# A change to a kernel

A Trainium2 kernel in raw Bass. Each change is traced through the code before it is run; then its result is given, and at the end why.

## The inputs

From the reference program:

~~~python
D_MODEL = 1024
BATCH = 1
SEQ = 256
DEPTH = 2
DEC_BATCH = 8
DEC_SEQ = 4
PAST_LEN = 256
PAGE_SIZE = 128
HEAD_DIM = 64
N_HEADS_A = D_MODEL // HEAD_DIM
MOBA_BLOCK = 256
MOBA_TOPK = 3
MOBA_QCHUNK = 128
DIL_GROUPS = ((128, 1), (512, 4), (2048, 16))
N_GROUPS_B = len(DIL_GROUPS)
N_HEADS_B = D_MODEL // (2 * HEAD_DIM)
W_MAX = max(w for w, _ in DIL_GROUPS)
ROT_DIM = HEAD_DIM // 4
ROPE_THETA = 500000.0
ATTN_SCALE = HEAD_DIM ** -0.5
D_FF = 2816
N_EXPERTS = 8
TOP_K = 2
D_FF_EXPERT = 3584
MOE_BLOCK = 128
N_A_LAYERS = DEPTH // 2
N_B_LAYERS = DEPTH - N_A_LAYERS
N_DENSE = (DEPTH + 1) // 2
N_MOE = DEPTH // 2
RMS_EPS = 1e-6
kernel_name = 'yoco_moba_dilated_moe_step'
~~~

The reference program's inputs, by name, type and shape:

~~~text
x_prompt: float32 [1, 256, 1024]
x_sample: float32 [8, 4, 1024]
cache_a_k: float32 [1, 20, 128, 16, 64]
cache_a_v: float32 [1, 20, 128, 16, 64]
cache_b_k: float32 [8, 256, 8, 64]
cache_b_v: float32 [8, 256, 8, 64]
page_table: int32 [8, 2]
norm_attn_a: float32 [1, 1024]
w_qkv_a: float32 [1, 1024, 3072]
qnorm_a: float32 [1, 64]
knorm_a: float32 [1, 64]
w_o_a: float32 [1, 1024, 1024]
norm_kv_b: float32 [1024]
w_kv_b: float32 [1024, 1024]
knorm_b: float32 [64]
norm_attn_b: float32 [1, 1024]
w_q_b: float32 [1, 1024, 1536]
qnorm_b: float32 [1, 64]
w_o_b: float32 [1, 512, 1024]
norm_ffn: float32 [2, 1024]
w_gu_dense: float32 [1, 1024, 5632]
w_down_dense: float32 [1, 2816, 1024]
w_router: float32 [1, 1024, 8]
w_gu_moe: float32 [1, 8, 1024, 7168]
w_down_moe: float32 [1, 8, 3584, 1024]
~~~

## The kernel

This version passes the check below. Parts that the changes do not touch are left out, as marked.

~~~python
import concourse.bass as bass
from concourse import mybir
from contextlib import ExitStack
F32 = mybir.dt.float32
F32R = mybir.dt.float32r
I32 = mybir.dt.int32
ALU = mybir.AluOpType
ACT = mybir.ActivationFunctionType
AXX = mybir.AxisListType.X
AXXY = mybir.AxisListType.XY
P = 128
D = 1024
KD = D // P
SEQ = 256
NSEQ, QLEN = 8, 4
NSAMP = NSEQ * QLEN
# ... lines 17 to 20 left out
DH = 64
HA, HB, GB = 16, 8, 3
FF = 2816
KF = FF // P
NE = 8
# ... lines 26 to 30 left out
TB = [(0, P), (P, P), (2 * P, NSAMP)]
# ... lines 32 to 37 left out
CAP, NG = 96, 3
HALF_W = (512, 384)
# ... lines 40 to 44 left out
EXP_AT = [sum(EXP_SIZE[:q]) for q in range(PER + 1)]
OVER = 5
CONST = {}
# ... lines 48 to 54 stand in the diff
NCONST = _at
MASK_A = 384 + 2 * NSAMP
# ... lines 57 to 59 left out
P_, S_ = "p", "s"
PARTNER = [*range(8, 16), *range(0, 8), *range(16, 32)]
UNITS_A = [(P_, 0), (S_, 0), (P_, 1), (S_, 1), (P_, 2), (S_, 2), (P_, 3), (P_, 4), (P_, 5), (S_, 3), (P_, 6), (P_, 7)]
UNITS_B = [(P_, 0), (S_, 0), (P_, 1), (S_, 1), (P_, 2), (P_, 3)]
# ... lines 64 to 69 left out
def build_program(nc, io):
    ctx = ExitStack()
    with ctx:
# ... lines 73 to 75 left out
        def sem(name):
            if name not in named:
                named[name] = ctx.enter_context(nc.semaphore(name))
            return named[name]
# ... lines 80 to 84 left out
        cst = sb("cst", [P, NCONST])
        xT = sb("xT", [P, KD, T])
        sb("region", [P, REGION // 4])
        base = nc.sbuf_base - REGION
        def at(name, off, shape, dt=F32):
            size = 4
            for s in shape[1:]:
                size *= s
            assert off + size <= REGION, name
            return nc.alloc_sbuf_tensor_at(name, shape, dt, offset=base + off)
        def con(name, rows=P):
            a, b = CONST[name]
            return cst[0:rows, a:b]
        hh = at("hh", 30720, [P, KD, T], F32R)
        hl = at("hl", 39936, [P, KD, T], F32R)
        sq = at("sq", 49152, [P, KD, T])
        hn = at("hn", 58368, [P, KD, T])
# ... lines 102 to 112 left out
        def attention(tag, nh, ng, nmask, off):
# ... lines 114 to 132 left out
            b["kring"], b["vring"] = len(b["keys"]), len(b["vraw"])
            b["qrow"] = b["nj"] * 32
# ... lines 135 to 154 stand in the diff
        A["gained"], B["gained"] = [hn[:, 4 + i] for i in range(4)], [hn[:, i] for i in range(4)]
        A["z0"], B["z0"] = 0, 2 * (A["nj"] // 4)
        A["group_landed"], B["group_landed"] = 128, 256
        A["pieces"], A["nrot"], A["nv"] = 0, 16, 8
        B["pieces"], B["nrot"], B["nv"] = QKV_P + WO_P + GU_P + DN_P, 16, 4
        A["score_banks"], A["pt_banks"], A["pv_banks"], A["s_bank"] = (0, 1, 7, 5), (2,), (3, 4), 6
        B["score_banks"], B["pt_banks"], B["pv_banks"], B["s_bank"] = (0, 1, 2, 5, 7), (3,), (4,), 6
        V_BANKS = (4, 6)
# ... lines 163 to 170 left out
        def pt_bank(b, k):
            return ps[b["pt_banks"][k % len(b["pt_banks"])]]
# ... lines 173 to 188 left out
        xtok = at("xtok", 0, [P, 3, D])
# ... lines 190 to 193 left out
        xg = at("xg", 64512, [P, NG, 32 * KD])
        out_rows = at("out_rows", 70656, [P, NG, 256])
        htok = at("htok", 12288, [P, 3, D])
        mixed = [at("mixed0", 12288, [P, 3, D]), at("mixed1", 24576, [P, 3, D])]
        zeros = at("zeros", 92928, [P, NG, 256])
        am = at("am", 78848, [P, NG, 512])
        pm = at("pm", 86016, [P, 3, P])
        xgs = at("xgs", 89088, [P, D])
        out_toks = at("out_toks", 73728, [P, D])
        rw = sb("rw", [P, KD, NE])
# ... lines 204 to 211 stand in the diff
        rowf = at("rowf", 93184, [P, 4, 3])
        rowi = at("rowi", 93312, [P, 4, 3], I32)
        mst = at("mst", 95264, [P, 3, 8])
# ... lines 215 to 227 left out
        psum = ctx.enter_context(nc.psum_tensor("psum", [P, 8, 512], F32))
        ps = [psum[:, i, :] for i in range(8)]
        def cols(w, lo, n):
            return w[:, lo:lo + n].rearrange("(k p) n -> p k n", p=P)
        W = []
# ... lines 233 to 268 left out
        def tile_count(tiles, m):
            p0, per, tiles0 = tiles
            if m % per == per - 1:
                return p0 + m // per + 1
# ... lines 273 to 279 stand in the diff
            return KD * NORMS[tag] + k + 1
# ... lines 281 to 331 left out
                eng.wait_ge(sem(f"finished_{tg}"), b["nrot"])
# ... lines 333 to 343 left out
        def _(eng):
            eng.dma_start(cst[:, G0:NCONST], io["const"][:, G0:NCONST]).then_inc(sem("gains_loaded"), 16)
            eng.dma_start(xT[:, 0:KD // 2, :], io["xT"][:, 0:KD // 2, :]).then_inc(sem("x_loaded"), 16)
            eng.dma_start(xT[:, KD // 2:KD, :], io["xT"][:, KD // 2:KD, :]).then_inc(sem("x_rest"), 16)
            eng.dma_start(cst[:, F0:F0 + P], io["const"][:, F0:F0 + P]).then_inc(sem("sum_loaded"), 16)
# ... lines 349 to 351 left out
                eng.dma_start(cst[:, lo:hi], io["const"][:, lo:hi]).then_inc(sem("const_loaded"), 16)
            for p in range(2, RAW):
                load_piece(eng, p, W[p])
            eng.dma_start(A["mask"][:, :], io["mask_a"]).then_inc(sem("mask_loaded_a"), 16)
# ... lines 356 to 385 left out
            eng.wait_ge(sem("normed_b"), B["nv"])
# ... lines 387 to 396 left out
            def expert_loads(n, e, e_next, h_next, last=False):
                for q in range(RING, PER if last else PER + RING):
                    eng.wait_ge(pieces_used, PER * n + PRE + q - RING + 1)
                    expert_load(n, q, e if q < PER else e_next)
                    if q == RING + 2:
                        eng.wait_ge(sem("out_copied"), n + 1)
                        eng.dma_start(block_rows(o_rows, n), out_toks[0:CAP, :])\
# ... lines 404 to 410 stand in the diff
            for n in range(NE - 2):
                expert_loads(n, n, n + 1, n + 1)
            eng.wait_ge(sem("route_ready"), 3)
# ... lines 414 to 424 left out
            for i in range(6):
                c, half = i // 2, i % 2
                t0, w = TB[c]
# ... lines 428 to 432 left out
        def _(eng):
# ... lines 434 to 443 left out
            def sine(b, r):
                eng.wait_ge(sem(f"shuffled_{b['tag']}"), r + 1)
                nc.gpsimd.tensor_tensor(sq[:, 5 + r % 3], sq[:, 5 + r % 3], con("sin"), ALU.mult).then_inc(sem(f"waved_{b['tag']}"), 1)
            def store_keys(b, out):
                k0 = 8 if b is A else 0
                for half in range(2):
                    lo, hi = b["nj"] // 2 * half, b["nj"] // 2 * (half + 1)
                    eng.wait_ge(sem(f"finished_{b['tag']}"), k0 + hi)
                    eng.dma_start(out[P * lo:P * hi, :].rearrange("(j p) t -> p j t", p=P), b["kT"][:, lo:hi, :])\
# ... lines 453 to 460 stand in the diff
                eng.dma_start(out[SEQ:T, :], b["vtok"][0:NSAMP, 2, :]).then_inc(sem(f"v_stored_{b['tag']}"), 16)
            def value_load(b, n):
                tg, slot = b["tag"], n % b["vring"]
                z, groups = n // 4, b["nj"] // 4
                seq, lo = 4 * (z // groups) + n % 4, 512 * (z % groups)
                loaded = sem(f"vraw_loaded{z}")
                if n >= b["vring"]:
                    eng.wait_ge(sem(f"spv_done_{tg}"), n - b["vring"] + 1)
# ... lines 469 to 477 left out
            eng.wait_ge(sem("const_loaded"), 32)
# ... lines 479 to 484 left out
                value_load(A, n)
# ... lines 486 to 493 stand in the diff
            def norm_add(tag, before):
                for k in range(1, KD):
                    if k == 1:
                        eng.wait_ge(sem("norm_squared"), norm_count(tag, 0) - POOL_SQ)
                    else:
                        eng.wait_ge(sem("norm_added"), before + k - 1)
                    eng.wait_ge(sem("norm_squared"), norm_count(tag, k) - POOL_SQ)
                    nc.gpsimd.tensor_tensor(sq[:, 0], sq[:, 0], sq[:, k], ALU.add).then_inc(sem("norm_added"), 1)
# ... lines 502 to 513 left out
            eng.dma_start(B["mask"][:, :], io["mask_b"]).then_inc(sem("mask_loaded_b"), 16)
# ... lines 515 to 519 left out
            eng.wait_ge(sem("gained_b"), B["nrot"])
# ... lines 521 to 524 left out
            eng.wait_ge(sem("qblk_b"), 2)
# ... lines 526 to 535 stand in the diff
            def add_groups(k):
# ... lines 537 to 555 left out
                        value_load(B, n)
# ... lines 557 to 567 stand in the diff
                w = TB[c][1]
                for i in range(2):
                    nc.gpsimd.indirect_dma_start(h_flat, bass.IndirectOffsetOnAxis(ap=rowi[0:w, i, c:c + 1], axis=0),
                                                 htok[0:w, c, :], None).then_inc(sem("rows_moved"), 16)
# ... lines 572 to 581 left out
        def _(eng):
# ... lines 583 to 592 left out
                    eng.wait_ge(sem("norm_squared"), k - POOL_SQ + 1)
# ... lines 594 to 597 left out
                eng.wait_ge(sem("norm_added"), added)
# ... lines 599 to 609 left out
                eng.wait_ge(sem("const_loaded"), 32)
# ... lines 611 to 666 left out
                    ins = nc.tensor.transpose(ps[V_BANKS[v % 2]][0:n, t0:t0 + P], b["vT"][:, v, t0:t0 + n], con("ident"))
                ins.then_inc(sem(f"vtok_turned_{tg}"), 1)
            def attend(b):
# ... lines 670 to 677 left out
                            eng.wait_ge(sem(f"normed_{tg}"), b["nv"] - 3 + (bank - nt) % 4)
                        else:
                            eng.wait_ge(sem(f"finished_{tg}"), b["nrot"])
# ... lines 681 to 685 left out
                    eng.wait_ge(sem(f"finished_{tg}"), b["nrot"] - nj + j + 1)
# ... lines 687 to 705 left out
                                ins = nc.tensor.matmul(ps[score_bank(b, k, g)][32 * c:32 * c + 32, 0:T].rearrange("p (b n) -> p b n", n=32), b["qblk"][:, at_:at_ + 32],
                                                       b["keys"][(4 * z + s) % b["kring"]][:, :, c, :], start=s == 0, stop=s == 3)
# ... lines 708 to 717 left out
                        eng.wait_ge(sem(f"normed_{tg}"), b["nv"])
# ... lines 719 to 724 left out
                        nc.tensor.transpose(bank[:, c * P:(c + 1) * P], p[:, c * P:(c + 1) * P], con("ident"))
                    w = P if kind == P_ else NSAMP
                    nc.tensor.transpose(bank[0:w, 2 * P:3 * P], p[:, 2 * P:2 * P + w], con("ident")).then_inc(sem(f"pt_turned_{tg}"), 1)
# ... lines 728 to 730 left out
                        eng.wait_ge(sem(f"normed_{tg}"), b["nv"])
# ... lines 732 to 738 left out
                            ins = nc.tensor.matmul(pv_out(b, j)[64 * i:64 * i + 64, t0:t0 + n], b["vtok"][:, c, h * DH:(h + 1) * DH],
                                                   b["pt"][:, h % 4, 2 * P * c:2 * P * c + n], start=c == 0, stop=c == 1)
                            if c == 1:
                                ins.then_inc(sem(f"pv_done_{tg}"), 1)
                def sample_values(k, z):
                    j0 = 4 * z % nj
                    eng.wait_ge(sem(f"pt_copied_{tg}"), k + 1)
                    if z >= 1:
# ... lines 747 to 769 stand in the diff
                if ng > 1:
# ... lines 771 to 802 left out
            def residual(p0, tiles, tag, b, early=False):
# ... lines 804 to 806 left out
                for m in range(2) if early else range(KD):
# ... lines 808 to 821 left out
                    if not early:
# ... lines 823 to 830 stand in the diff
            attend(A)
# ... lines 832 to 872 left out
                    ins.then_inc(pieces_used, 1)
# ... lines 874 to 919 stand in the diff
                for c, (t0, w) in enumerate(TB):
                    if c == 2:
                        eng.wait_ge(sem("y_added"), 2)
                    for r in range(NG):
# ... lines 924 to 928 left out
            def one_hot_turn(r):
                if r == 0:
                    eng.wait_ge(sem("one_hot"), 2)
                if r == 2:
                    eng.wait_ge(sem("pmt_copied"), 1)
# ... lines 934 to 948 stand in the diff
                eng.wait_ge(exp_loaded[q % RING], 16 * (PER // RING) * n + 16 * (before + q // RING + 1))
            def gate_or_up(n, q):
                half, part, k = q // 16, q // 8 % 2, q % 8
                wd = HALF_W[half]
                take_expert(n, q)
                for r in range(NG):
                    for j in range(4):
                        ins = nc.tensor.matmul(ps[NG * part + r][32 * j:32 * j + 32, 0:wd], xg[:, r, 32 * k:32 * k + 32],
# ... lines 957 to 963 stand in the diff
                for q in range(8, EXP_GU):
                    if q == 8:
                        eng.wait_ge(sem("x_rows"), 6)
                    if q == 16:
                        eng.wait_ge(sem("silu_done"), 6 * n + NG)
                    if q == 24:
                        eng.wait_ge(sem("gated_up"), 6 * n + NG)
# ... lines 971 to 978 left out
                for dq in range(EXP_DN):
                    q = EXP_GU + dq
                    take_expert(n, q)
                    if dq == 0:
                        eng.wait_ge(sem("act_ready"), 6 * n + NG)
                        eng.wait_ge(sem("out_copied"), n + 1)
                        if last:
                            eng.wait_ge(sem("pmt_copied"), NG)
                    for k in range(DN_CHUNKS[dq]):
                        if kk == 16:
                            eng.wait_ge(sem("act_ready"), 6 * n + 2 * NG)
                        for r in range(NG):
                            for j in range(4):
                                ins = nc.tensor.matmul(ps[6 + r // 2][32 * j:32 * j + 32, 256 * (r % 2):256 * (r % 2) + 256], act[:, r, 32 * kk:32 * kk + 32],
                                                       wexp[:, q % RING, k * D + 256 * j:k * D + 256 * j + 256],
# ... lines 994 to 1004 stand in the diff
            eng.wait_ge(sem("route_ready"), 3)
# ... lines 1006 to 1016 left out
        def _(eng):
            eng.wait_ge(sem("gains_loaded"), 16)
            done = [0]
            def split_upto(p):
                while done[0] <= min(p, PRE - 1):
                    src = W[done[0]]
# ... lines 1023 to 1026 left out
                nc.scalar.activation(sq[:, k], xT[:, k], ACT.Square).then_inc(sem("norm_squared"), 1)
# ... lines 1028 to 1053 left out
            def copy_values(b, v):
# ... lines 1055 to 1058 left out
                bank = ps[V_BANKS[v % 2]]
# ... lines 1060 to 1062 left out
            def attend(b):
                tg, nj, ng = b["tag"], b["nj"], b["ng"]
                def copy_probs(k, kind, u):
                    eng.wait_ge(sem(f"pt_turned_{tg}"), k + 1)
# ... lines 1067 to 1082 stand in the diff
                    p = b["p"][:, k % b["ps"]]
                    s0 = score_bank(b, k, 0)
                    src = psum[:, s0:s0 + 1, :] if ng == 1 else p
                    if kind == P_:
                        eng.wait_ge(sem(f"maxed_{tg}"), u + 1)
                        st = b["st"][:, u % 4]
                        for i, (lo, hi) in enumerate(((0, P), (P, 384))):
                            nc.scalar.activation(p[:, :, lo:hi], src[:, :, lo:hi], ACT.Exp, bias=st[:, 8 + i:9 + i],
                                                 accum_out=st[:, 12 + i:13 + i]).then_inc(sem(f"exped_{tg}"), 1)
                    else:
                        eng.wait_ge(sem(f"smaxed_{tg}"), u + 1)
                        st = b["sst"][:, u % 2]
                        nc.scalar.activation(p[:, :, 0:T], src[:, :, 0:T], ACT.Exp, bias=st[:, 4:5], accum_out=st[:, 6:7])                            .then_inc(sem(f"exped_{tg}"), 1)
                def normalise(k, u):
                    st, p = b["st"][:, u % 4], b["p"][:, k % b["ps"], 0]
                    eng.wait_ge(sem(f"groups_added_{tg}"), u + 1)
                    eng.wait_ge(sem(f"totals_{tg}"), u + 1)
                    nc.scalar.activation(p[:, 0:P], p[:, 0:P], ACT.Copy, scale=st[:, 16:17])
# ... lines 1101 to 1107 stand in the diff
                    nc.scalar.activation(b["ohi"][:, j0:j0 + 4, t0:t0 + 16].rearrange("p j (s q) -> p j s q", q=QLEN),
                                         ps[b["s_bank"]][:, 0:64].rearrange("p (s j q) -> p j s q", s=4, j=4), ACT.Copy).then_inc(sem("so_high"), 1)
                def output_high(j):
                    eng.wait_ge(sem(f"pv_done_{tg}"), 2 * j + 2)
                    nc.scalar.activation(b["ohi"][:, j, 0:SEQ], pv_out(b, j), ACT.Copy).then_inc(sem(f"o_copied_{tg}"), 1)
# ... lines 1113 to 1201 left out
            for k in range(KD):
                norm_hi("g_attn_b", k, hh2)
# ... lines 1204 to 1206 left out
            attend(B)
# ... lines 1208 to 1234 stand in the diff
                    .then_inc(sem(tag), 1)
            def expert(n, last=False):
                def silu(half, r):
                    wd = HALF_W[half]
                    eng.wait_ge(pieces_used, PER * n + PRE + 16 * half + 8)
                    if half == 1:
                        eng.wait_ge(sem("gated_up"), 6 * n + r + 1)
                    nc.scalar.activation(sg[:, r, 0:wd], ps[r][:, 0:wd], ACT.Silu).then_inc(sem("silu_done"), 1)
# ... lines 1243 to 1251 left out
                for r in range(NG):
                    silu(0, r)
                if last:
                    for r in range(NG):
                        eng.wait_ge(sem("one_hot_turned"), r + 1)
# ... lines 1257 to 1266 stand in the diff
            over = eng.value_load(tab[0:1, T_N:T_N + 1], min_val=0, max_val=OVER)
# ... lines 1268 to 1280 left out
        def _(eng):
# ... lines 1282 to 1284 left out
            def split_upto(p):
                while done[0] <= min(p, PRE - 1):
                    src = W[done[0]]
# ... lines 1288 to 1314 left out
                        V.tensor_tensor(b["vT"][:, m - nrot], ps[m % 4][:, 0:T], b["rs"][:, 0], ALU.mult).then_inc(sem(f"normed_{tg}"), 1)
# ... lines 1316 to 1347 left out
                        eng.wait_ge(sem(f"pt_turned_{tg}"), k - b["ps"] + 1)
# ... lines 1349 to 1353 left out
                            ins = V.tensor_tensor_reduce(out=out, in0=at_, in1=b["mask"][:, 384 * g + lo:384 * g + hi], scale=1.0,
                                                         scalar=-3.0e38, op0=ALU.add, op1=ALU.max, accum_out=st[:, ng * i + g:ng * i + g + 1])
# ... lines 1356 to 1374 left out
                        V.tensor_tensor(bank[:, PAST:T], bank[:, PAST:T], b["mask"][:, 384 + NSAMP * gr:384 + NSAMP * (gr + 1)], ALU.add)\
# ... lines 1376 to 1380 left out
                            eng.wait_ge(sem(f"pt_turned_{tg}"), k - b["ps"] + 1)
# ... lines 1382 to 1461 left out
            eng.wait_ge(sem("const_loaded"), 32)
# ... lines 1463 to 1510 left out
            g1 = CONST["g_ffn1"][0]
            chain(V.memset(rwg[:, :, :], 0.0))
            V.tensor_tensor(rwg[:, :, 0:NE], rw[:, :, :], cst[:, g1:g1 + KD].unsqueeze(2).to_broadcast([P, KD, NE]), ALU.mult).then_inc(sem("router_scaled"), 1)
# ... lines 1514 to 1516 left out
            V.memset(sel[:, :, :], 0.0)
            chain(V.memset(mst[:, :, :], 1.0))
            V.memset(mst[:, :, 0], 0.0).then_inc(sem("mst_ready"), 1)
# ... lines 1520 to 1526 stand in the diff
                return mst[:, :, col:col + 1].to_broadcast([P, 3, NE])
            iota = con("expert").rearrange("p (c e) -> p c e", e=NE)
            def first_max(src, top, onehot):
                chain(V.tensor_reduce(mst[:, :, top], s3(src), AXX, ALU.max))
                chain(V.tensor_tensor(s3(2), s3(src), bc(top), ALU.is_ge))
# ... lines 1532 to 1538 left out
            eng.wait_ge(sem("column_ready"), 1)
# ... lines 1540 to 1546 left out
            eng.wait_ge(sem("placed"), 1)
# ... lines 1548 to 1554 left out
                ins.then_inc(sem("one_hot"), 1)
# ... lines 1556 to 1561 left out
                ins.then_inc(sem("one_hot"), 1)
# ... lines 1563 to 1568 left out
            def add_rows(i):
                c, half = i // 2, i % 2
                w = TB[c][1]
                if i == 0:
                    eng.wait_ge(sem("route_ready"), 4)
                eng.wait_ge(sem("scattered"), c + 1)
                y = xtok[0:w, c, 512 * half:512 * half + 512].rearrange("p (j d) -> p j d", j=2)
                src = psum[0:w, 4 * (c % 2) + 2 * half:4 * (c % 2) + 2 * half + 2, 0:256]
                V.scalar_tensor_tensor(out=y, in0=src, scalar=gslot[0:w, c, NE - 1:NE], in1=y, op0=ALU.mult, op1=ALU.add)\
                    .then_inc(sem("y_added"), 1)
            one_hot(0)
            chain(V.tensor_tensor(mst[:, :, 3], mst[:, :, 6], mst[:, :, 5], ALU.subtract))
            V.tensor_tensor(mst[:, :, 3], mst[:, :, 3], mst[:, :, 2], ALU.mult).then_inc(sem("mst_ready"), 1)
# ... lines 1582 to 1592 stand in the diff
            j0 = CONST["slots"][0]
            eng.wait_ge(sem("route_ready"), 1)
            chain(V.tensor_tensor_scan(ov(2), ov(1), ov(0), 0.0, ALU.mult, ALU.add))
            starts = ov(2).rearrange("p (e b) -> p e b", b=2)[:, :, 0]
            V.scalar_tensor_tensor(out=ovf[:, 3, 0:NE], in0=starts, scalar=float(CAP), in1=con("extra"), op0=ALU.mult, op1=ALU.add)
# ... lines 1598 to 1606 left out
            V.tensor_copy(rowi.rearrange("p k c -> p (k c)"), rowf.rearrange("p k c -> p (k c)")).then_inc(sem("route_ready"), 1)
# ... lines 1608 to 1619 left out
            V.tensor_copy(tab[:, :], tabf[:, :]).then_inc(sem("route_ready"), 1)
            eng.wait_ge(sem("column_ready"), 2)
# ... lines 1622 to 1626 left out
            V.tensor_tensor(gslot[:, :, :], s3(2), s3(3), ALU.add).then_inc(sem("route_ready"), 1)
            def expert(n, first=False, last=False):
# ... lines 1629 to 1641 left out
                for half in range(2):
                    if half == 1 and last:
                        eng.wait_ge(sem("rows_moved"), 192)
                        eng.wait_ge(sem("x_rows"), 6)
                        eng.wait_ge(sem("route_ready"), 4)
# ... lines 1647 to 1650 left out
                    for r in range(NG):
                        turn(half, r)
                if not last:
                    eng.wait_ge(pieces_used, PER * n + PRE + EXP_GU)
                    eng.wait_ge(sem("xg_loaded"), 16 * n + 16)
                    for r in range(NG):
# ... lines 1657 to 1662 stand in the diff
            over = eng.value_load(tab[0:1, T_N:T_N + 1], min_val=0, max_val=OVER)
# ... lines 1664 to 1675 left out
def constants():
    import numpy as np
    c = np.zeros((P, NCONST), np.float32)
    def put(name, a):
        lo, hi = CONST[name]
# ... lines 1681 to 1687 left out
    half = DH // 8
# ... lines 1689 to 1719 left out
        new = np.arange(NSAMP)[None, :]
# ... lines 1721 to 1734 left out
    return tuple(np.where(m, 0.0, NEG).astype(np.float32) for m in (ma, mb))
# ... lines 1736 to 1743 left out
    at = np.cumsum([0] + DN_CHUNKS)
    parts += [chunks[:, at[i]:at[i + 1]].transpose(0, 2, 1, 3) for i in range(EXP_DN)]
    return np.concatenate([a.reshape(NE, -1) for a in parts], axis=1)
def kernel(x_prompt, x_sample, cache_a_k, cache_a_v, cache_b_k, cache_b_v, page_table,
# ... lines 1748 to 1754 left out
    x = np.concatenate([np.asarray(x_prompt).reshape(SEQ, D), np.asarray(x_sample).reshape(NSAMP, D)], axis=0)
    const = constants()
    for name, v in (("g_attn_a", norm_attn_a), ("g_ffn0", norm_ffn[0]), ("g_kv", norm_kv_b), ("g_attn_b", norm_attn_b),
# ... lines 1758 to 1763 stand in the diff
    mask_a, mask_b = masks()
    arrays = dict(
        xT=np.ascontiguousarray(x.reshape(T, KD, P).transpose(2, 1, 0)), const=const, mask_a=mask_a, mask_b=mask_b,
        cache_a_k=np.asarray(cache_a_k).reshape(NPHYS, 4, 32, 2, 4, P).transpose(3, 0, 5, 1, 4, 2).reshape(2, NPHYS, P, 4 * PAGE), cache_a_v=np.asarray(cache_a_v).reshape(1, NPHYS, PAGE, HA * DH),
        cache_b_k=np.asarray(cache_b_k).reshape(NSEQ, 8, 32, 4, P).transpose(0, 4, 1, 3, 2).reshape(NSEQ, P, 4 * PAST), cache_b_v=np.asarray(cache_b_v).reshape(NSEQ, PAST, HB * DH),
# ... lines 1769 to 1784 left out
~~~

## The check

Each version is built for the chip and then run in the instruction-level simulator with its race detector on. The run must end, and the outputs must be finite and agree with the reference within bounds. A version can fail by a data race, a semaphore race, a deadlock, NaN or inf, wrong values, a read of memory that it has not written, or a refusal by the build. The simulator fills memory that was never written with NaN and refuses most reads of bytes that still belong to an earlier tile.

## Change 1, to the kernel above

~~~diff
--- before.py
+++ after.py
@@ -48,7 +48,7 @@
 _at = 0
 for _name, _n in (("ident", P), ("headsum", 32), ("headspread", P), ("featsum", P), ("cos", T), ("sin", T), ("before", P),
                   ("ones", P), ("slots", P), ("expert", NE * 3), ("over", 2 * NE * 2), ("row0", 3 * NE), ("extra", NE), ("fold", NE),
-                  ("g_attn_a", KD), ("g_ffn0", KD), ("g_kv", KD), ("g_attn_b", KD), ("g_ffn1", KD),
+                  ("g_attn_a", KD), ("g_ffn0", KD), ("g_kv", KD), ("g_attn_b", KD), ("g_ffn1", KD), ("g_slots", KD),
                   ("qn_a", 1), ("kn_a", 1), ("qn_b", 1), ("kn_b", 1), ("eps", 1)):
     CONST[_name] = (_at, _at + _n)
     _at += _n
@@ -135,20 +135,19 @@
             b["qblk"] = at(f"qblk_{tag}", off["qblk"], [P, ng * 4 * b["qrow"] + 32])
             b["p"] = at(f"p_{tag}", off["p"], [P, b["ps"], ng, 384])
             b["pt"] = nc.alloc_sbuf_tensor_at(f"pt_{tag}", [P, 4, 384], F32, offset=wlo_base + 4 * PIECE * off["pt"])
-            b["sblk"] = at(f"sblk_{tag}", off["sblk"], [P, 4 * 264])
-            b["spn"] = at(f"spn_{tag}", off["spn"], [P, P])
-            b["pvs"] = at(f"pvs_{tag}", off["pvs"], [P, P])
+            b["spt"] = at(f"spt_{tag}", off["spt"], [P, 384])
+            b["pvs"] = at(f"pvs_{tag}", off["pvs"], [P, 512])
             b["st"] = at(f"st_{tag}", off["st"], [P, 4, 20])
             b["sst"] = sb(f"sst_{tag}", [P, 2, 10])
             return b
         KS, VS, RS = 4 * 4 * T, 4 * 1024, 4 * PIECE
         A = attention("a", HA, 1, MASK_A, dict(
-            q=0, k=9216, v=18432, p=49152, pt=2, st=55296, vT=58368, qblk=58368, pvs=55808, sblk=62592, spn=66816, mask=96384, ps=4, units=UNITS_A,
+            q=0, k=9216, v=18432, p=49152, pt=2, st=55296, vT=58368, qblk=58368, pvs=62592, spt=64640, mask=96384, ps=4, units=UNITS_A,
             keys=[(False, 67712), (False, 67712 + KS), (True, 2 * RS), (True, 2 * RS + KS), (True, 2 * RS + 2 * KS)] + [(True, KS * i) for i in range(3)]
                 + [(False, 30720 + KS * i) for i in range(4)],
             vraw=[(False, 80000 + VS * i) for i in range(4)] + [(True, 4 * RS + VS * i) for i in range(4)]))
         B = attention("b", HB, GB, MASK_B, dict(
-            q=0, k=13824, v=18432, pt=0, pvs=85632, p=49152, vT=62976, st=29696, qblk=78848, sblk=24576, spn=85120, mask=86656, ps=4, units=UNITS_B,
+            q=0, k=13824, v=18432, pt=0, pvs=27648, p=49152, vT=62976, st=29696, qblk=78848, spt=85120, mask=86656, ps=4, units=UNITS_B,
             keys=[(True, 2 * RS + KS * i) for i in range(4)] + [(False, 30720 + KS * i) for i in range(4)],
             vraw=[(True, 2 * RS + 4 * KS + VS * i) for i in range(3)] + [(False, 67584 + VS * i) for i in range(2)]))
         A["rs"], B["rs"] = at("rs_a", 76928, [P, 2, T]), rs
@@ -204,8 +203,8 @@
         rwg = at("rwg", 96256, [P, KD, 32])
         ovw = at("ovw", 96256, [P, 256])
         lg = rt[:, 1, :]
-        FIRST_BANKS = (5, 0)
-        HN_BANK, X_BANK = (0, 1, 2, 3, 4, 6), (1, 2, 3, 4, 6, 7)
+        FIRST_BANKS = (7, 5)
+        ROW_BANK = (0, 1, 2, 3, 4, 6)
         sel = at("sel", 93696, [P, 12, 3 * NE])
         pslot = at("pslot", 94848, [P, 3, NE])
         gslot = at("gslot", 94944, [P, 3, NE])
@@ -273,7 +272,6 @@
             return tiles0 + (m // per) * (per - 1) + m % per + 1
         G0, F0 = CONST["g_attn_a"][0], CONST["featsum"][0]
         POOL_SQ, WARM = 6, 4
-        ROW_SQ, ROW_ADD = 3 * KD - POOL_SQ, 2 * (KD - 1)
         NORMS = dict(norm_a=0, norm_f=1, norm_b=2, norm_b2=3)
         NORM_BANK = dict(norm_a=7, norm_f=3, norm_b=7)
         def norm_count(tag, k):
@@ -404,7 +402,7 @@
                             .then_inc(sem("last_stored" if last else "out_stored"), 16)
                     if q == 20 and not last:
                         eng.wait_ge(sem("rows_moved"), 96)
-                        eng.wait_ge(sem("xg_ready"), n + 1)
+                        eng.wait_ge(sem("xg_ready"), 2 * n + 2)
                         eng.dma_start(xgs[:, :], h_flat[bass.ds(h_next * CAP, P), :]).then_inc(sem("xg_loaded"), 16)
             def entry(at, most):
                 return eng.value_load(tab[0:1, at], min_val=0, max_val=most)
@@ -453,8 +451,6 @@
                         .then_inc(sem(f"k_stored_{b['tag']}"), 16)
             def clear_queries(b):
                 nc.gpsimd.memset(b["qblk"][:, :], 0.0).then_inc(sem(f"qblk_{b['tag']}"), 1)
-            def clear_probabilities(b):
-                nc.gpsimd.memset(b["sblk"][:, :], 0.0).then_inc(sem("sblk_cleared"), 1)
             def store_values(b, out):
                 eng.wait_ge(sem(f"vtok_done_{b['tag']}"), b["nj"])
                 eng.dma_start(out[0:SEQ, :].rearrange("(b p) n -> p b n", p=P), b["vtok"][:, 0:2, :]).then_inc(sem(f"v_stored_{b['tag']}"), 16)
@@ -486,8 +482,6 @@
             store_keys(A, io["ak"])
             eng.wait_ge(sem("vtok_turned_a"), 4)
             clear_queries(A)
-            eng.wait_ge(sem("vtok_turned_a"), A["nj"])
-            clear_probabilities(A)
             for n in range(A["vring"], 2 * A["nj"]):
                 value_load(A, n)
             store_values(A, io["av"])
@@ -526,10 +520,6 @@
             eng.wait_ge(pieces_split, B["pieces"] + (B["nrot"] + B["nv"]) // 2 + 2)
             new_keys(eng, nc.gpsimd.tensor_copy, B, 0)
             eng.wait_ge(sem("new_keys_b"), 1)
-            eng.wait_ge(sem("normed_b"), B["nv"])
-            eng.wait_ge(sem("spread_b"), B["nrot"])
-            clear_probabilities(B)
-            eng.wait_ge(sem("sblk_cleared"), 2)
             eng.wait_ge(pieces_used, PRE - SPL + 1)
             for n in (5, 6):
                 value_load(B, n)
@@ -557,11 +547,11 @@
             store_values(B, io["bv"])
             for k in range(1, KD):
                 if k == 1:
-                    eng.wait_ge(sem("norm_squared"), ROW_SQ + 1)
+                    eng.wait_ge(sem("row_squared"), 1)
                 else:
-                    eng.wait_ge(sem("norm_added"), ROW_ADD + k - 1)
-                eng.wait_ge(sem("norm_squared"), ROW_SQ + k + 1)
-                nc.gpsimd.tensor_tensor(sq[:, 0], sq[:, 0], sq[:, k], ALU.add).then_inc(sem("norm_added"), 1)
+                    eng.wait_ge(sem("row_added"), k - 1)
+                eng.wait_ge(sem("row_squared"), k + 1)
+                nc.gpsimd.tensor_tensor(sq[:, 0], sq[:, 0], sq[:, k], ALU.add).then_inc(sem("row_added"), 1)
             eng.wait_ge(sem("rows_ready"), 6)
             eng.wait_ge(sem("route_ready"), 2)
             for c in range(3):
@@ -747,23 +737,25 @@
                         eng.wait_ge(sem(f"so_copied_{tg}"), z)
                     eng.wait_ge(sem(f"vraw_loaded{z}"), b["group_landed"])
                     for c in range(4):
-                        nc.tensor.matmul(out_bank[32 * c:32 * c + 32, 0:P], b["spn"][0:NSAMP, 32 * c:32 * c + 32],
-                                         b["vtok"][0:NSAMP, 2, (j0 + c) * P:(j0 + c + 1) * P], start=True, stop=False)
+                        new = b["vtok"][0:NSAMP, 2, (j0 + c) * P:(j0 + c + 1) * P].unsqueeze(1).to_broadcast([NSAMP, 4, P])
+                        nc.tensor.matmul(out_bank[32 * c:32 * c + 32, :].rearrange("p (s n) -> p s n", s=4),
+                                         b["spt"][0:NSAMP, 2 * P + 32 * c:2 * P + 32 * c + 32], new, start=True, stop=False)
                     for s in range(4):
                         n = 4 * z + s
                         slot = n % b["vring"]
                         for half in range(2):
                             for c in range(4):
-                                at_ = 2 * P * s + P * half + 32 * c
-                                ins = nc.tensor.matmul(out_bank[32 * c:32 * c + 32, 0:P], b["sblk"][:, at_:at_ + 32],
+                                ins = nc.tensor.matmul(out_bank[32 * c:32 * c + 32, s * P:(s + 1) * P],
+                                                       b["spt"][:, half * P + 32 * c:half * P + 32 * c + 32],
                                                        b["vraw"][slot][:, half, c * P:(c + 1) * P], start=False, stop=s == 3 and half == 1)
                         ins.then_inc(sem(f"spv_done_{tg}"), 1)
-                pick = con("ident").rearrange("p (j s h q) -> p h s j q", j=4, s=4, h=2)
+                pick = con("ident").rearrange("p (j s h q) -> p s h j q", j=4, s=4, h=2)
                 def pick_rows(z):
                     eng.wait_ge(sem("so_scaled"), b["z0"] + z + 1)
-                    for r in range(2):
-                        ins = nc.tensor.matmul(out_bank[64 * r:64 * r + 64, 0:64].rearrange("p (s j q) -> p s j q", s=4, j=4),
-                                               b["pvs"][:, 64 * r:64 * r + 64], pick[:, r], start=True, stop=True)
+                    for s in range(4):
+                        for r in range(2):
+                            ins = nc.tensor.matmul(out_bank[64 * r:64 * r + 64, 16 * s:16 * s + 16], b["pvs"][:, s * P + 64 * r:s * P + 64 * r + 64],
+                                                   pick[:, s, r], start=True, stop=True)
                     ins.then_inc(sem("picked"), 1)
                 n, lag = len(b["units"]), 1 if ng == 1 else 2
                 turn_values(b, nj - 2)
@@ -823,8 +815,6 @@
                         ins.then_inc(tile_sem(tiles, m), 1)
                     if tag == "wob" and m == 5:
                         router(0)
-            eng.wait_ge(sem("const_loaded"), 32)
-            nc.tensor.matmul(ps[6][:, 256:512].rearrange("p (r n) -> p r n", r=2), con("ident"), con("ident").unsqueeze(1).to_broadcast([P, 2, P]), start=True, stop=True)
             for k in range(KD):
                 norm_sum("norm_a", k)
             project(A, tiles_a, lambda m: ("norm_a", hh, hl))
@@ -874,46 +864,37 @@
             project(B, tiles_b, lambda m: ("norm_b2", hh2, hl2) if 4 <= m < 16 else ("norm_b", hh, hl))
             attend(B)
             residual(P_WOB, tiles_wob, "wob", B)
-            def turn_rows(src, bank, i):
+            def turn_rows(i):
                 half, c = i % 2, i // 2
                 t0, w = TB[c]
                 for u in range(4):
-                    ins = nc.tensor.transpose(ps[bank][0:w, u * P:(u + 1) * P], src[:, 4 * half + u, t0:t0 + w], con("ident"))
-                return ins
-            def turn_gained(i):
-                if i == 0:
-                    eng.wait_ge(sem("x_gained"), KD)
-                turn_rows(hn, HN_BANK[i], i).then_inc(sem("gained_turned"), 1)
-            def turn_raw(i):
-                eng.wait_ge(sem("rows_ready"), (2, 3, 4, 5, 6, 6)[i])
-                if i == 5:
-                    eng.wait_ge(sem("route_ready"), 1)
-                turn_rows(xT, X_BANK[i], i).then_inc(sem("x_turned"), 1)
+                    ins = nc.tensor.transpose(ps[ROW_BANK[i]][0:w, u * P:(u + 1) * P], xT[:, 4 * half + u, t0:t0 + w], con("ident"))
+                ins.then_inc(sem("x_turned"), 1)
             router(1)
-            turn_gained(0)
-            turn_gained(1)
+            turn_rows(0)
+            turn_rows(1)
             eng.wait_ge(sem("logits_copied"), 1)
             for c, (t0, w) in enumerate(TB):
                 ins = nc.tensor.matmul(ps[7][0:w, 8 * c:8 * c + 8], lg[:, t0:t0 + w], con("fold"), start=True, stop=True)
             ins.then_inc(sem("logits_turned"), 1)
-            eng.wait_ge(sem("norm_added"), ROW_ADD + KD - 1)
+            eng.wait_ge(sem("row_added"), KD - 1)
             for c, (t0, w) in enumerate(TB):
                 ins = nc.tensor.matmul(ps[5][0:w, c:c + 1], sq[:, 0, t0:t0 + w], con("ones")[:, 0:1], start=True, stop=True)
             ins.then_inc(sem("rows_summed"), 1)
             for i in range(2, 6):
-                turn_gained(i)
+                turn_rows(i)
             eng.wait_ge(sem("chosen"), 1)
             for c, (t0, w) in enumerate(TB):
                 for d in range(c + 1):
                     wd = TB[d][1]
                     tri = con("before" if d == c else "ones", wd)[:, 0:w]
                     ins = nc.tensor.matmul(ps[7][0:w, 32 + 8 * c:40 + 8 * c], tri, sel[0:wd, 0, 8 * d:8 * d + 8], start=d == 0, stop=d == c)
+            ins.then_inc(sem("placed"), 1)
+            eng.wait_ge(sem("column_ready"), 1)
             for d in range(3):
                 wd = TB[d][1]
-                ins = nc.tensor.matmul(ps[7][:, 56:64], con("ones", wd), sel[0:wd, 0, 8 * d:8 * d + 8], start=d == 0, stop=d == 2)
+                ins = nc.tensor.matmul(ps[5][:, 0:8], con("ones", wd), sel[0:wd, 0, 8 * d:8 * d + 8], start=d == 0, stop=d == 2)
             ins.then_inc(sem("placed"), 1)
-            turn_raw(0)
-            turn_raw(1)
             def scatter():
                 eng.wait_ge(sem("pmt_copied"), NG)
                 eng.wait_ge(sem("last_copied"), 2)
@@ -934,15 +915,14 @@
                 for c, (t0, w) in enumerate(TB):
                     ins = nc.tensor.transpose(ps[(6, 7, 6)[r]][:, t0:t0 + w], pm4[0:w, c, r, :], con("ident", w)[:, 0:w])
                 ins.then_inc(sem("one_hot_turned"), 1)
-            def gather():
-                eng.wait_ge(sem("one_hot"), 1)
-                for c, (t0, w) in enumerate(TB):
-                    eng.wait_ge(sem("rows_ready"), 2 * c + 2)
-                    for r in range(NG):
+            def gather(part):
+                for k in range(4):
+                    out = ps[FIRST_BANKS[part]][:, 0:4 * CAP].rearrange("p (r k s) -> p k r s", r=NG, k=4)[:, k]
+                    for c, (t0, w) in enumerate(TB):
                         for j in range(4):
-                            ins = nc.tensor.matmul(ps[FIRST_BANKS[r // 2]][32 * j:32 * j + 32, 256 * (r % 2):256 * (r % 2) + 256],
-                                                   pm[0:w, c, 32 * r:32 * r + 32], htok[0:w, c, 256 * j:256 * j + 256],
-                                                   start=c == 0 and r != 1, stop=c == 2, skip_group_check=r < 2)
+                            lo = 256 * j + 32 * (4 * part + k)
+                            ins = nc.tensor.matmul(out[32 * j:32 * j + 32], htok[0:w, c, lo:lo + 32],
+                                                   pm[0:w, c, 0:CAP].rearrange("p (r s) -> p r s", r=NG), start=c == 0, stop=c == 2)
                 ins.then_inc(sem("rows_gathered"), 1)
             def take_expert(n, q):
                 before = PRE // RAW if q % RING < RAW else 0
@@ -957,7 +937,7 @@
                                                wexp[:, q % RING, wd * j:wd * j + wd], start=k == 0, stop=k == KD - 1)
                 ins.then_inc(pieces_used, 1)
             def expert_begin(n):
-                eng.wait_ge(sem("xg_ready"), n + 1)
+                eng.wait_ge(sem("xg_ready"), 2 * n + 2)
                 for q in range(8):
                     gate_or_up(n, q)
             def expert(n, last=False):
@@ -994,11 +974,18 @@
                                                        start=kk == 0 and r != 1, stop=kk == KE - 1, skip_group_check=r < 2)
                         kk += 1
                     ins.then_inc(pieces_used, 1)
-            gather()
-            for i in range(2, 6):
-                turn_raw(i)
-            eng.wait_ge(sem("x_rows"), 2)
-            expert_begin(0)
+            eng.wait_ge(sem("one_hot"), 1)
+            eng.wait_ge(sem("rows_ready"), 6)
+            gather(0)
+            eng.wait_ge(sem("route_ready"), 1)
+            gather(1)
+            eng.wait_ge(sem("x_rows"), 3)
+            eng.wait_ge(sem("xg_ready"), 1)
+            for q in range(4):
+                gate_or_up(0, q)
+            eng.wait_ge(sem("xg_ready"), 2)
+            for q in range(4, 8):
+                gate_or_up(0, q)
             for n in range(NE - 1):
                 expert(n)
                 expert_begin(n + 1)
@@ -1067,16 +1054,12 @@
                     if kind == P_:
                         if u >= 4:
                             eng.wait_ge(sem(f"pv_done_{tg}"), u - 3)
-                        nc.scalar.activation(b["pt"][:, u % 4, :], pt_bank(b, k)[:, 0:384], ACT.Copy).then_inc(sem(f"pt_copied_{tg}"), 1)
-                        return
-                    if u == 0:
-                        eng.wait_ge(sem("sblk_cleared"), 1 if b is A else 2)
+                        dst = b["pt"][:, u % 4, :]
                     else:
-                        eng.wait_ge(sem(f"spv_done_{tg}"), 4 * u)
-                    blk = b["sblk"][:, :].rearrange("p (s y) -> p s y", y=264)[:, :, 0:2 * P].rearrange("p s (k x) -> p s k x", x=32)[:, :, :, 0:8]
-                    nc.scalar.activation(b["spn"][0:NSAMP, :], pt_bank(b, k)[0:NSAMP, 2 * P:3 * P], ACT.Copy)
-                    nc.scalar.activation(blk, pt_bank(b, k)[:, 0:2 * P].rearrange("p (k s x) -> p s k x", s=4, x=8), ACT.Copy)\
-                        .then_inc(sem(f"pt_copied_{tg}"), 1)
+                        if u >= 1:
+                            eng.wait_ge(sem(f"spv_done_{tg}"), 4 * u)
+                        dst = b["spt"][:, :]
+                    nc.scalar.activation(dst, pt_bank(b, k)[:, 0:384], ACT.Copy).then_inc(sem(f"pt_copied_{tg}"), 1)
                 def exp(k, kind, u):
                     if k >= b["ps"] and ng == 1:
                         eng.wait_ge(sem(f"pt_turned_{tg}"), k - b["ps"] + 1)
@@ -1101,7 +1084,7 @@
                     nc.scalar.activation(p[:, P:384], p[:, P:384], ACT.Copy, scale=st[:, 17:18]).then_inc(sem(f"probs_{tg}"), 1)
                 def scale_out(z):
                     eng.wait_ge(sem(f"spv_done_{tg}"), 4 * (z + 1))
-                    nc.scalar.activation(b["pvs"][:, :], ps[b["s_bank"]][:, 0:P], ACT.Copy, scale=b["sst"][:, z % 2, 8:9])                        .then_inc(sem("so_scaled"), 1)
+                    nc.scalar.activation(b["pvs"][:, :], ps[b["s_bank"]][:, :], ACT.Copy, scale=b["sst"][:, z % 2, 8:9])                        .then_inc(sem("so_scaled"), 1)
                 def sample_high(z):
                     eng.wait_ge(sem("picked"), b["z0"] + z + 1)
                     t0, j0 = SEQ + 16 * (z // (nj // 4)), 4 * z % nj
@@ -1208,27 +1191,31 @@
             split_upto(PRE - 1)
             for k in range(KD):
                 eng.wait_ge(sem("added_wob"), k + 1)
-                nc.scalar.activation(sq[:, k], xT[:, k], ACT.Square).then_inc(sem("norm_squared"), 1)
+                nc.scalar.activation(sq[:, k], xT[:, k], ACT.Square).then_inc(sem("row_squared"), 1)
                 if k == 4:
                     nc.scalar.activation(qs[:, 0:1], eps, ACT.Sqrt)
             eng.wait_ge(sem("routed"), 1)
             nc.scalar.activation(lg, ps[6][:, 0:T], ACT.Copy).then_inc(sem("logits_copied"), 1)
+            def copy_row(i, scaled):
+                half, c = i % 2, i // 2
+                w = TB[c][1]
+                rows = ps[ROW_BANK[i]][0:w, :]
+                eng.wait_ge(sem("x_turned"), i + 1)
+                if scaled:
+                    nc.scalar.activation(htok[0:w, c, 512 * half:512 * half + 512], rows, ACT.Copy, scale=mst[0:w, c, 2:3]).then_inc(sem("rows_ready"), 1)
+                else:
+                    nc.scalar.activation(xtok[0:w, c, 512 * half:512 * half + 512], rows, ACT.Copy).then_inc(sem("x_rows"), 1)
+            copy_row(0, False)
+            copy_row(1, False)
             eng.wait_ge(sem("mst_ready"), 1)
             eng.wait_ge(sem("rows_summed"), 1)
             nc.scalar.activation(mst[:, 0:2, 1], ps[5][:, 0:2], ACT.Sqrt, bias=eps, scale=1.0 / D)
             nc.scalar.activation(mst[0:NSAMP, 2, 1:2], ps[5][0:NSAMP, 2:3], ACT.Sqrt, bias=con("eps", NSAMP), scale=1.0 / D).then_inc(sem("column_ready"), 1)
             eng.wait_ge(sem("row_factor"), 1)
             for i in range(6):
-                half, c = i % 2, i // 2
-                w = TB[c][1]
-                eng.wait_ge(sem("gained_turned"), i + 1)
-                nc.scalar.activation(htok[0:w, c, 512 * half:512 * half + 512], ps[HN_BANK[i]][0:w, :], ACT.Copy, scale=mst[0:w, c, 2:3])\
-                    .then_inc(sem("rows_ready"), 1)
-            def copy_raw(i):
-                half, c = i % 2, i // 2
-                w = TB[c][1]
-                eng.wait_ge(sem("x_turned"), i + 1)
-                nc.scalar.activation(xtok[0:w, c, 512 * half:512 * half + 512], ps[X_BANK[i]][0:w, :], ACT.Copy).then_inc(sem("x_rows"), 1)
+                copy_row(i, True)
+            for i in range(2, 6):
+                copy_row(i, False)
             def out_copy(i, tag):
                 r0, nr = 2 * i, 2 - i
                 nc.scalar.activation(out_rows[:, r0:r0 + nr, :].rearrange("p r d -> p (r d)"), ps[6 + i][:, 0:256 * nr], ACT.Copy)\
@@ -1257,10 +1244,9 @@
                         nc.scalar.activation(pmt4[:, r, :], ps[(6, 7, 6)[r]][:, 0:T], ACT.Copy).then_inc(sem("pmt_copied"), 1)
                 for r in range(NG):
                     silu(1, r)
-            for i in range(6):
-                copy_raw(i)
             eng.wait_ge(sem("mst_ready"), 2)
             nc.scalar.activation(mst[:, :, 4], mst[:, :, 3], ACT.Exp).then_inc(sem("column_ready"), 1)
+            eng.wait_ge(sem("xg_ready"), 2)
             for n in range(NE - 1):
                 expert(n)
             eng.wait_ge(sem("route_ready"), 3)
@@ -1520,7 +1506,6 @@
             for m in range(KD):
                 eng.wait_ge(tile_sem(tiles_wob, m), tile_count(tiles_wob, m))
                 add_tile(m, "wob")
-                V.tensor_scalar(hn[:, m], xT[:, m], cst[:, g1 + m:g1 + m + 1], None, ALU.mult).then_inc(sem("x_gained"), 1)
             def s3(i, rows=P):
                 return sel[0:rows, i, :].rearrange("p (c e) -> p c e", e=NE)
             def bc(col):
@@ -1582,11 +1567,17 @@
             ov = lambda i: ovf[:, i, :]
             ovb = CONST["over"][0]
             ov_e, ov_b = cst[:, ovb:ovb + 16], cst[:, ovb + 16:ovb + 32]
-            cnt = ps[7][:, 56:64].unsqueeze(2).to_broadcast([P, NE, 2])
+            cnt = ps[5][:, 0:8].unsqueeze(2).to_broadcast([P, NE, 2])
+            eng.wait_ge(sem("placed"), 2)
             V.tensor_tensor(ov(0).rearrange("p (e b) -> p e b", b=2), cnt, ov_b.rearrange("p (e b) -> p e b", b=2), ALU.is_gt).then_inc(sem("route_ready"), 1)
-            eng.wait_ge(sem("rows_gathered"), 1)
-            V.transpose(xg[:, 0:2, :].rearrange("p r n -> p (r n)"), ps[FIRST_BANKS[0]][:, 0:512])
-            V.transpose(xg[:, 2, :], ps[FIRST_BANKS[1]][:, 0:256]).then_inc(sem("xg_ready"), 1)
+            gs = CONST["g_slots"][0]
+            def gains(k0, nk):
+                return cst[:, gs + k0:gs + k0 + nk].unsqueeze(1).unsqueeze(3).to_broadcast([P, NG, nk, 32])
+            for part in range(2):
+                eng.wait_ge(sem("rows_gathered"), part + 1)
+                V.tensor_tensor(xg[:, :, 128 * part:128 * part + 128].rearrange("p r (k s) -> p r k s", k=4),
+                                ps[FIRST_BANKS[part]][:, 0:4 * CAP].rearrange("p (r k s) -> p r k s", r=NG, k=4), gains(4 * part, 4), ALU.mult)\
+                    .then_inc(sem("xg_ready"), 1)
             def fours(lo):
                 return ovw[:, lo:lo + 16 * OVER].rearrange("p (j x) -> p j x", j=OVER)
             four = lambda a: a.unsqueeze(1).to_broadcast([P, OVER, 16])
@@ -1657,6 +1648,9 @@
                         for j in range(4):
                             ins = V.transpose(xg[32 * j:32 * j + 32, r, :], xgs[32 * r:32 * r + 32, 256 * j:256 * j + 256])
                     ins.then_inc(sem("xg_ready"), 1)
+                    eng.wait_ge(sem("xg_ready"), 2 * n + 3)
+                    rows = xg[:, :, :].rearrange("p r (k s) -> p r k s", k=KD)
+                    V.tensor_tensor(rows, rows, gains(0, KD), ALU.mult).then_inc(sem("xg_ready"), 1)
             for n in range(NE - 1):
                 expert(n, first=n == 0)
             eng.wait_ge(sem("route_ready"), 3)
@@ -1758,6 +1752,8 @@
                     ("g_ffn1", norm_ffn[1])):
         lo, hi = CONST[name]
         const[:, lo:hi] = np.asarray(v).reshape(KD, P).T
+    lo, hi = CONST["g_slots"]
+    const[:, lo:hi] = np.asarray(norm_ffn[1]).reshape(4, KD, 32).transpose(0, 2, 1).reshape(P, KD)
     for name, v in (("qn_a", qnorm_a), ("kn_a", knorm_a), ("qn_b", qnorm_b), ("kn_b", knorm_b)):
         lo, hi = CONST[name]
         const[:, lo] = np.tile(np.asarray(v).reshape(DH), 2)
~~~

### Trace

1. The hunks, in order.
 - CONST: adds `g_slots` (KD = 8 columns).
 - Attention buffers: `sblk`/`spn` become `spt` [P,384]; `pvs` grows to [P,512]; new offsets in A and B.
 - Banks: `FIRST_BANKS` becomes (7,5); `ROW_BANK` replaces `HN_BANK`/`X_BANK`. ROW_SQ/ROW_ADD go.
 - SP: the `xg_ready` threshold becomes 2n+2.
 - Pool: both `clear_probabilities` calls and their waits go; row sums move to `row_squared`/`row_added`.
 - PE: `sample_values`, `pick_rows`, row turns, counts, `gather` and the first expert are rewritten; the bank 6 identity matmul is removed.
 - ACT: `copy_probs`, `scale_out` and row copies are rewritten; a wait on `xg_ready` 2 is added.
 - DVE: the `hn` product is removed, counts are read from bank 5, gains are multiplied into `xg`.
 - Host: fills `g_slots`.

2. Constants. `g_slots` stands after `g_ffn1`, so inside `cst[:, G0:NCONST]`, which the `gains_loaded` DMA brings in. The host writes row 32j+i, column k = norm[256j+32k+i]. Growth is 32 bytes a partition. Written and loaded under that name.

3. A's offsets. `qblk` ends at 58368 + 4·1056 = 62592; `pvs` 62592–64640; `spt` 64640–66176; keys begin at 67712. Does this overwrite `vT` (58368–67584, tiles of 1152)? `pvs` and `spt` touch tiles 3 to 6 only; tile 7 starts at 66432. `turn_values(b, nj - 2)` turns tile 6 before the unit loop, and ACT's first `spt` write follows `pt_turned_a`, raised by a later PE transpose. The Trainium skill says matmuls complete in program order. The removed Pool wait on all 8 tiles is therefore not missed.

4. B's offsets. `qblk` ends at 78848 + 6272 = 85120; `spt` 85120–86656, where the mask starts. `pvs` 27648–29696, where `st` starts; `vtok_b` ends at 24576. A's `vtok` reaches 30720, so can `pvs_b` hit A's value store still reading? `st_b` at 29696 lies in the same tile row of `vtok_a`, and `scale_out` runs after maxima and score units that already write `st_b`; the wait for that store is in left-out lines, but it must precede the `st_b` write, which precedes `pvs_b`. No earlier exposure is shown.

5. Removed Pool waits in B. The next lines are a wait on `pieces_used` at `PRE - SPL + 1` and `value_load(B, n)` for 5 and 6. That wait is met once PE has used the last projection piece. No remaining printed line waits on `sblk_cleared`.

6. `copy_probs` reads 128 partitions of `pt_bank[:, 0:384]`, while an S unit's third transpose writes only 32 rows of columns 256–384. Are rows 32–127 unwritten? Both unit lists begin with (P_, 0), whose third transpose has w = 128, and `pt_banks` has one bank in each layer. The rows hold finite old data. PE then reads only `spt[0:NSAMP, ...]` there. Reuse waits `spv_done` 4u. Closed.

7. Sample values. The first matmul writes 32 rows × 512 columns with a zero-step moving operand of 4×128, start=True; it fills one bank exactly. Then s = 0..3 add into columns s·128 to s·128+128 without start, where bits are set. All four column tiles are separate quadrants. Out[(j,s',h,q), s·128+d] holds the wanted block at s' = s. `pick` ordered p s h j q takes column set (j,s,r,q), giving out[64r+d, 16s+(j,q)], matching `sample_high`'s "(s j q)". The output slice is flat 16 against a moving operand 4×4; element counts agree, and no stated rule needs equal dims. Every pick matmul starts and stops alone, so a later start loses nothing.

8. The removed identity matmul filled `ps[6][:,256:512]`. Does a later read depend on it? The new spv matmul writes all 512 columns on all 128 partitions in A, and `scale_out` reads after it. Any reader before A's first sample unit would lie in left-out lines such as `copy_values`; this stays a small open risk.

9. Row sums. ACT raises `row_squared` eight times; Pool waits 1, k+1, and `row_added` k−1, seven adds; PE waits `KD - 1` = 7. The older norms keep their own counts, as the row sums came last.

10. Row turns. PE runs `router(1)` before reading all of `xT`; its waits are left out, but it needs `xT` tiles 4 to 7, the last ones added. Rows 0 and 1 go to banks 0 and 1; 2 to 5 to 2, 3, 4, 6 after `logits_copied`. ACT copies 0 and 1 raw, then all six scaled, then 2 to 5 raw: `x_rows` 2, `rows_ready` 6, `x_rows` 6. `xtok` (0–12288) overlays B's queries, whose last PE users precede `x_turned`.

11. Bank 5. Row sums 0:3 are read by ACT, then `column_ready` 1; PE waits that before counts in 0:8. `placed` is 1, then 2; DVE waits 2 before `cnt`. `gather(1)` waits `route_ready` 1, raised by that read. Bank 7: DVE consumes placements before `one_hot`, which `gather(0)` awaits. Does a cycle arise? ACT's `column_ready` needs `mst_ready`, `rows_summed` and x_turned 2, all earlier. No cycle.

12. Gather. For each k, c = 0..2 completes the groups before k+1's start clears bits; the four j are distinct quadrants. Partition 32j+i, column 32k+s of group r holds htok[.., 256j+32k+i]. That is the layout the 32×32 DVE transposes give from `xgs`, and the layout of `g_slots`. Thus `htok`, now without gain, gets its gain in both paths.

13. DVE products. The `gains` operand has free dims 3, nk, 32, within three; only one input is PSUM; all start at partition 0. In place, same elements. `xg` previously overlaid `hn`, which is no longer written here.

14. `xg_ready` counts. Parts give 1, 2; expert 0's turns give 3, DVE waits 2·0+3, the product gives 4. `expert_begin(1)` waits 4; SP for n = 1 waits 4 before reloading `xgs`. n = 6: turns 15, product 16; `expert_begin(7)` waits 16. Consistent.

15. First expert banks. q 0–3 use k 0–3, part 0 of `xg`, banks 0–2: `x_rows` 3 means rows 0–2 were copied both ways. q 4–7 wait `xg_ready` 2. q 8 writes banks 3–5 after `x_rows` 6 and DVE's bank 5 read. Down matmuls use 6 and 7, both released. ACT's added wait on 2 depends on PE work before expert 0, so it cannot block itself.

16. Weighing. No printed line shows a fault. The riskiest new access is `spt`/`pvs` over A's `vT`, closed by `turn_values(b, nj - 2)` before `pt_turned_a`. Residual doubt lies in the dropped bank 6 fill and the flat pick output. The forecast is a pass.

Verdict before the run: it passes the check (chance of passing: 80 in 100).

### Result

The version passed the check. It also gave the right result on a Trainium2 chip.

## Why change 1 passed

A near version failed with a data race:

~~~text
PsumBankConflict: PSUM bank conflict (core 0): Activation READ(psum) and the earlier PE WRITE(psum) both use PSUM bank 7, partitions 0-31, and nothing orders them: the earlier instruction is PE instruction #3772 and engine Activation is only synchronized with PE instructions through #3728.
Prior Instruction I-7357 :  PE Matmult out=[dt.float32@psum_set+3680:[[4096, 32], [128, 3], [1, 32]]] in=[dt.float32@pm_119_set+128:[[384, 128], [1, 96]], dt.float32@htok_114_set+1120:[[3072, 128], [1, 32]]] start_tensor_calc=False stop_tensor_calc=False tile_size=(128, 32) tile_position=(0, 0) 
[cut]
~~~

From that version to this one:

~~~diff
--- before.py
+++ after.py
@@ -1247,4 +1247,5 @@
             eng.wait_ge(sem("mst_ready"), 2)
             nc.scalar.activation(mst[:, :, 4], mst[:, :, 3], ACT.Exp).then_inc(sem("column_ready"), 1)
+            eng.wait_ge(sem("xg_ready"), 2)
             for n in range(NE - 1):
                 expert(n)
~~~

The riskiest place is PSUM bank 7 before expert 0. `FIRST_BANKS = (7, 5)` puts `gather(0)` in bank 7, and ACT's `expert` copies from `ps[6 + r // 2]`, so `r` = 2 is bank 7. PE waits `out_copied` at `n + 1`, so this copy precedes expert 0's down product; its lines are left out.

The message names the PE side: offset 3680 is bank 7, column 96; `htok` offset 1120 gives c = 1, j = 0, k = 3 of `gather(0)`. That is its 41st matmul. Counting matmuls back from #3772 over 40 gather matmuls and three count matmuls gives #3728, the last one of the first `placed`. ACT likely knew of it only through `mst_ready` 2, with nothing covering the gather.

The added `eng.wait_ge(sem("xg_ready"), 2)` closes this: DVE raises 2 only after `rows_gathered` 2, so both gathers are complete and bank 7 has been read. In the kernel before the change, `copy_raw` waited for `x_turned` 6, and PE issued the last four of those six turns after `gather()`.

The rule comes from the message, and the PSUM page agrees: two engines on one bank and quadrant need an order. The page says the hardware raises an error when such accesses overlap in time; no chip run of the near version is shown.

The trace in hindsight. The forecast was right, but the trace never tested the access that the near version shows to be fragile. Step 11 checked bank 7 only for DVE's placements against `gather(0)`, not for ACT's reads. Step 15 met the added wait and asked only whether it could block; it did not say what the wait orders. Its "both released" for banks 6 and 7 rested on left-out lines, as did step 4's value-store argument and step 11's "DVE consumes placements before `one_hot`". Recounted offsets, `xg_ready` values and bank uses agree with the code; The pass settles in the simulator step 8's doubt about the removed bank 6 fill and step 7's flat pick output; the chip run gave the right result too.

To carry over. When a change moves a matmul group into another PSUM bank and drops or reorders copies that carried a semaphore wait, list every engine's next access to that bank and check that some wait still covers the last matmul of the group.
